# A change to a kernel

A Trainium2 kernel in raw Bass. Each change is traced through the code before it is run; then its result is given, and at the end why.

## The inputs

From the reference program:

~~~python
D_MODEL = 1024
BATCH = 1
SEQ = 1024
DEPTH = 2
DEC_BATCH = 1
DEC_SEQ = 64
PAST_LEN = 512
CHUNK = 64
HEAD_DIM = 64
SB_WIDTH = D_MODEL // 2
SB_HEADS = SB_WIDTH // HEAD_DIM
SGU_WIDTH = D_MODEL // 2
SGU_GROUPS = 8
SGU_GROUP_DIM = SGU_WIDTH // SGU_GROUPS
SGU_CHUNK = 128
QBLK = 128
IN_WIDTH = 3 * SB_WIDTH + 2 * SGU_WIDTH
MIX_WIDTH = SB_WIDTH + SGU_WIDTH
SSM_GROUP = 16
SSM_GROUPS = D_MODEL // SSM_GROUP
SSM_STATE = 64
STEP_MIN = 1e-3
STEP_MAX = 1e-1
_FFN_RAW = (8 * D_MODEL + 2) // 3
FFN_HIDDEN = ((_FFN_RAW + 255) // 256) * 256
N_AB = (DEPTH + 1) // 2
N_SSM = DEPTH // 2
RMS_EPS = 1e-6
kernel_name = 'stream_sb_gmlp_s5_step'
~~~

The reference program's inputs, by name, type and shape:

~~~text
x_prompt: float32 [1, 1024, 1024]
x_sample: float32 [1, 64, 1024]
cache_sb_k: float32 [1, 1, 512, 8, 64]
cache_sb_v: float32 [1, 1, 512, 8, 64]
state_ssm_re: float32 [1, 1, 64, 64]
state_ssm_im: float32 [1, 1, 64, 64]
norm_mix: float32 [2, 1024]
norm_ffn: float32 [2, 1024]
norm_final: float32 [1024]
ab_w_in: float32 [1, 1024, 2560]
sgu_w: float32 [1, 8, 128, 128]
sgu_b: float32 [1, 8, 128]
ab_w_out: float32 [1, 1024, 1024]
ssm_lam_re: float32 [1, 64, 64]
ssm_lam_im: float32 [1, 64, 64]
ssm_log_step: float32 [1, 64]
ssm_b_re: float32 [1, 64, 64, 16]
ssm_b_im: float32 [1, 64, 64, 16]
ssm_c_re: float32 [1, 64, 16, 64]
ssm_c_im: float32 [1, 64, 16, 64]
ssm_d: float32 [1, 1024]
ssm_w_glu: float32 [1, 1024, 2048]
ffn_w_gate: float32 [2, 1024, 2816]
ffn_w_up: float32 [2, 1024, 2816]
ffn_w_down: float32 [2, 2816, 1024]
~~~

## The kernel

This version passes the check below. Parts that the changes do not touch are left out, as marked.

~~~python
from contextlib import ExitStack
import concourse.bass as bass
from concourse import mybir
from concourse.alu_op_type import AluOpType as ALU
F32 = mybir.dt.float32
F32R = mybir.dt.float32r
ACT = mybir.ActivationFunctionType
P = 128
D = 1024
KD = D // P
SEQ, DEC = 1024, 64
T = SEQ + DEC
TILES = [(i * P, min(P, T - i * P)) for i in range((T + P - 1) // P)]
CHUNKS = [(0, 384), (384, 384), (768, 320)]
NC = len(CHUNKS)
HD = 64
# ... lines 17 to 20 left out
IN_TILES = 20
ZT = [GT, UT, GT + 1, UT + 1, GT + 2, UT + 2, GT + 3, UT + 3] + [KT + j for j in range(4)] + [QT + j for j in range(4)] + [VT + j for j in range(4)]
KIND = ["g", "u"] * 4 + ["k"] * 4 + ["q"] * 4 + ["v"] * 4
ZS = [sum(k != "u" for k in KIND[:t]) for t in range(IN_TILES)]
# ... lines 25 to 33 left out
GELU = ACT.Gelu_apprx_tanh
L = 8
NCH = T // L
CW = (L + 1) * 16
GP = 32
# ... lines 39 to 44 left out
def slot(t):
    return t % 4
def step(c, i, b):
    return c if i is None else c + i * b
def build(nc, A, O):
    with ExitStack() as ctx:
        sems = {}
        def sem(name):
            if name not in sems:
                sems[name] = ctx.enter_context(nc.semaphore(name))
            return sems[name]
# ... lines 56 to 58 left out
        def plan(off, *specs):
            got = []
            for name, shape, dt in specs:
                n = 4
                for s in shape[1:]:
                    n *= s
                assert off + n <= SIZE, (name, off + n)
                got.append(nc.alloc_sbuf_tensor_at(name, shape, dt, offset=base + off))
                off += n
# ... lines 68 to 87 stand in the diff
        assert oa <= off_g + 2 * T * 4
        ug = [ug0, ug1]
        zlo, _ = plan(off_g + 8 * P * 4, ("zlo", [P, T], F32R))
        tokkv, oa = plan(off_a, ("tokkv", [P, 2, 9, P], F32))
        assert oa <= off_a + 3 * 3072
        KCOL = T + 64 + PAST
        kS, qS, vv, esp, tz, sphi, tri, comp, identr, dnegr, ost, oa = plan(
# ... lines 95 to 97 left out
        splo, _ = plan(off_x + 4 * (2 * KCOL + 4 * 576 + 13 * P), ("splo", [P, 4, 2, 512], F32R))
        ab2, fb2, oa = plan(off_a, ("ab2", [P, 2, 512], F32), ("fb2", [P, 2, 512], F32))
        nf, nsq, oa = plan(off_w + 4 * D * 4, ("nf", [P, 2, 512], F32), ("nsq", [P, 2, 512], F32))
        msum, mrm, oa = plan(off_w + 10 * D * 4, ("msum", [P, 2, 512], F32), ("mrm", [P, 2, 512], F32))
        hA, lA, _, rh, rl, xA, mst, oa = plan(
            off_h, ("hA", [P, KD * 512], F32R), ("lA", [P, KD * 512], F32R), ("hpad", [P, 512], F32), ("rh", [P, 3, 576], F32R),
            ("rl", [P, 3, 576], F32R), ("xA", [P, KD * 512], F32), ("mst", [P, 2, 576], F32))
        assert oa <= off_x
        kA1, qA1, oa = plan(off_h + KD * T * 4, ("kA1", [P, 2, 512], F32R), ("qA1", [P, 2, 2, 512], F32R))
        assert oa <= off_h + KD * T * 4 + 6 * 576 * 4
        hB, lB, xB, oa = plan(off_x, ("hB", [P, KD * 576], F32R), ("lB", [P, KD * 576], F32R), ("xB", [P, KD * 576], F32))
        hh, hl, xh = [hA, hB], [lA, lB], [xA, xB]
        eb, bo, co_, pb, _ = plan(off_x, ("eb", [P, 2, 8, NCH], F32), ("bo", [P, 8, 2, P], F32), ("co", [P, 8, 2, CW], F32),
                                  ("pb", [P, 2, GP, L], F32))
        zt, chi, clo, _ = plan(_, ("zt", [P, 512], F32), ("chi", [P, 512], F32R), ("clo", [P, 512], F32R))
        e32, _e = plan(off_x + 2 * 8 * NCH * 4, ("e32", [P, 2, GP, 32], F32))
        assert _ <= off_g
        ct, bb, pc, sc, ek, par, pp, off_t, = plan(
            off_g + 2 * T * 4, ("ct", [P, 2, GP, 16], F32), ("bb", [P, 2, GP, 16], F32), ("pc", [P, 2, GP, L + 1], F32),
            ("sc", [P, 20, GP], F32), ("ek", [P, 2, GP, 7], F32), ("par", [P, 5, GP], F32), ("pp", [P, 5, GP], F32))
        t1, t2, _ = plan(off_t, ("t1", [P, 8 * CW], F32), ("t2", [P, 8 * CW], F32))
        assert _ <= off_end
        lt, craw, lstep, _ = plan(off_t, ("lt", [P, 5, P], F32), ("craw", [P, 2, 8, 64], F32), ("lstep", [P, 2], F32))
# ... lines 121 to 124 left out
        br0, br1, btp, kt, oa = plan(o_rest, ("br0", [P, 4, 2, P], F32), ("br1", [P, 4, 2, P], F32), ("btp", [P, 4, 2, P], F32),
                                     ("kt", [P, 8, P], F32))
        br = [br0, br1]
        hp0, oa = plan(o_rest, ("hp0", [P, KD * 512], F32))
        hp1, oa = plan(o_rest, ("hp1", [P, KD * 576], F32))
        hp = [hp0, hp1]
        o_pad, o_mst = off_h + 2 * KD * 512 * 4, off_x - 2 * 576 * 4
        p4, carry, sfin, fin, rmo, own_mark, oa = plan(
# ... lines 133 to 135 left out
        cp, oa = plan(o_mst, ("cp", [P, 4, 2, CW], F32))
        zb, oa = plan(o_mst, ("zb", [P, 2, 576], F32))
        fout, oa = plan(o_mst, ("fout", [P, 4, P], F32))
# ... lines 139 to 147 left out
        yf0, yo, oa = plan(off_h, ("yf0", [P, KD * 512], F32), ("yo", [P, 2, D], F32))
        yf1, oa = plan(off_x, ("yf1", [P, KD * 576], F32))
        yf = [yf0, yf1]
        ps = ctx.enter_context(nc.psum_tensor("ps", [P, 8, 512], F32))
        kH, kL, qH, qL = (nc.dram_tensor(n, [SB, T], F32).ap() for n in ("kH", "kL", "qH", "qL"))
# ... lines 153 to 164 left out
        epsb = cols[:, 48:49]
# ... lines 166 to 179 left out
        def load_slab(sp, t, src, i=None, b=0):
            if t >= 2:
                sp.wait_ge(sem("w_lo"), step(t - 1, i, b))
            dst = raw[:, t % 2, :]
            if len(src.shape) == 3:
                dst = dst.rearrange("p (k n) -> p k n", k=KD)
            sp.dma_start(dst, src).then_inc(sem(f"raw_loaded{t % 2}"), 16)
        def slab_hi(act, t, left=None, count=0, i=None, b=0, per=0):
            act.wait_ge(sem(f"raw_loaded{t % 2}"), step(16 * (t // 2 + 1), i, 8 * b))
            if left:
                act.wait_ge(sem(left), step(count, i, per))
            act.activation(whi[:, slot(t), :], raw[:, t % 2, :], ACT.Copy).then_inc(sem("w_hi"), 1)
        def slab_lo(pool, t, i=None, b=0):
            pool.wait_ge(sem("w_hi"), step(t + 1, i, b))
            pool.tensor_tensor(wlo[:, slot(t), :], raw[:, t % 2, :], whi[:, slot(t), :].bitcast(F32),
                               ALU.subtract).then_inc(sem("w_lo"), 1)
# ... lines 196 to 200 left out
        def eight(pe, out, s, c, ready=None):
            s0, n = CHUNKS[c]
            for k in range(KD):
                if ready:
                    ready(c, k)
# ... lines 206 to 277 stand in the diff
            return sum(TOK_OUT[TOKS[i][0]] for i in range(m % 2, m, 2))
        def tok_pe(pe, m):
            kind, j = TOKS[m]
            if m:
                pe.wait_ge(sem("kv_used"), kv_taken(m))
            if kind == "c":
                pe.wait_ge(sem("zt_loaded"), 16 * (j + 1))
                for q in range(4):
# ... lines 286 to 292 stand in the diff
                    pe.wait_ge(sem("mix_take"), 4 * NC)
                for q, (s, w) in enumerate(TILES):
                    mm = pe.transpose(ps[0:w, q // 3, (q % 3) * P:(q % 3 + 1) * P], zst[ZS[t] % 2][:, s:s + w], ident[:])
            mm.then_inc(sem("kv_mm"), 1)
        def tok_act(act, m):
            kind, j = TOKS[m]
            act.wait_ge(sem("kv_mm"), m + 1)
            if m >= 2:
                act.wait_ge(sem(f"tok_out{m % 2}"), tok_sent(m))
                if TOKS[m - 2][0] == "g":
                    act.wait_ge(sem("mix_mm"), NC * (TOKS[m - 2][1] + 1))
                elif TOKS[m - 2][0] == "c":
                    act.wait_ge(sem("c_lo"), TOKS[m - 2][1] + 1)
            if kind == "c":
                act.activation(tokkv[:, m % 2, 0:4, :], ps[:, 0, 0:512].rearrange("p (b n) -> p b n", b=4), ACT.Copy).then_inc(sem("kv_used"), 1)
                if j:
                    act.wait_ge(sem("c_out"), 32 * j)
                act.activation(chi[:], ps[:, 0, 0:512], ACT.Copy).then_inc(sem("kv_used"), 1)
                return
            f = GELU if kind == "g" else ACT.Copy
            for b, n in ((0, 3), (1, 3), (2, 2)):
                act.activation(tokkv[:, m % 2, 3 * b:3 * b + n, :], ps[:, b, 0:n * P].rearrange("p (b n) -> p b n", b=n), f
                               ).then_inc(sem("kv_used"), 1)
            act.activation(tokkv[0:DEC, m % 2, 8, :], ps[0:DEC, 2, 256:384], f).then_inc(sem("kv_used"), 1)
# ... lines 317 to 329 left out
        def cache_pool(pool, m):
# ... lines 331 to 335 left out
            pool.tensor_tensor(clo[:], tokkv[:, m % 2, 0:4, :].rearrange("p b n -> p (b n)"), chi[:].bitcast(F32), ALU.subtract
# ... lines 337 to 347 left out
        def mix_pe(pe, j):
            pe.wait_ge(sem("kv_used"), kv_taken(j + 1))
            for c in range(NC):
                for r in range(3):
                    w = TILES[3 * c + r][1]
                    for a in range(2):
                        mm = pe.matmul(ps[64 * a:64 * a + 64, c, r * P:r * P + w],
                                       tokkv[0:w, j % 2, 3 * c + r, 64 * a:64 * a + 64], wsT[0:w, 2 * j + a, 0:w],
                                       start=True, stop=True, skip_group_check=True)
                mm.then_inc(sem("mix_mm"), 1)
        def mix_act(act, j):
            for c in range(NC):
                s = NC * j + c
                n = CHUNKS[c][1]
# ... lines 362 to 364 left out
                act.activation(mg[:, s % 2, 0:n], ps[:, c, 0:n], ACT.Copy).then_inc(sem("mix_take"), 1)
        def mix_pool(pool, j):
            for c in range(NC):
                s = NC * j + c
                s0, n = CHUNKS[c]
                pool.wait_ge(sem("mix_take"), s + 1)
                if s == 0:
                    pool.wait_ge(sem("bT_loaded"), 16 * 8)
                for r in range(3):
                    w = TILES[3 * c + r][1]
# ... lines 375 to 381 stand in the diff
        def xg_free(eng):
            for n in range(3):
                eng.wait_ge(sem(f"prep_out{n}"), 64)
            eng.wait_ge(sem("p_out"), 16)
            eng.wait_ge(sem("z_stored"), 32 * 8)
            eng.wait_ge(sem("c_out"), 32 * 4)
            eng.wait_ge(sem("mix_f"), 4 * NC)
        def front_done(eng):
            eng.wait_ge(sem("acc_ready"), NC * IN_TILES)
            eng.wait_ge(sem("acc_used"), NC * IN_TILES)
# ... lines 392 to 397 left out
        for half in range(2):
            for pr in range(HEADS // 2):
                for q0, w, blocks in (((0, 512, range(3, -1, -1)),), ((512, 512, range(7, -1, -1)), (SEQ, DEC, range(4, -1, -1))))[half]:
                    blocks = list(blocks)
                    for b in blocks:
                        if q0 < SEQ:
                            off = max(0, b * P - q0)
                            units.append(dict(pr=pr, q0=q0, off=off, w=w - off, kc=b * P, diag=b * P >= q0,
                                              vb=b if half or pr % 2 == 0 else 9 + b))
                        else:
                            units.append(dict(pr=pr, q0=q0, off=0, w=w, kc=SEQ if b == 4 else T + 64 + b * P,
# ... lines 409 to 422 left out
        def kq_rows(eng, p, keys, queries, kdst, qdst, s):
# ... lines 424 to 428 left out
            for v in range(2):
                for half in range(2):
                    src = (qH, qL)[(v + half) % 2]
                    for q0, c0, n in queries:
                        eng.dma_start(qdst[64 * half:64 * half + 64, :, v, c0:c0 + n].bitcast(F32),
                                      src[rows, q0:q0 + n].rearrange("(a d) t -> d a t", a=2)).then_inc(s, 16)
# ... lines 435 to 446 left out
        def kq_sample(eng, p):
            kq_rows(eng, p, [(kH, kL, SEQ, SEQ, DEC), (cH, cL, 0, T + 64, PAST)], [(SEQ, 512, DEC)], kS, qS, sem("ks_in"))
# ... lines 449 to 512 left out
        def at_pool_make(pool):
            xg_free(pool)
            pool.memset(vv[:, 8, :], 0.0).then_inc(sem("pool"), 1)
            pool.memset(kS[:, :, T:T + 64].bitcast(F32), 0.0).then_inc(sem("pool"), 1)
# ... lines 517 to 529 left out
            pool.tensor_copy(identr[:], ident[:]).then_inc(sem("at_made"), 1)
            pool.tensor_copy(dnegr[:], dneg).then_inc(sem("at_made"), 1)
        def at_act(act, i):
# ... lines 533 to 536 left out
            if 1 <= i <= NU and units[i - 1]["last"]:
# ... lines 538 to 540 left out
                if u["half"] == 0:
                    o = u["pr"] * 512
                    act.activation(hA[:, o:o + m], ps[:, 7, 0:m], ACT.Copy).then_inc(sem("o_hi"), 1)
                else:
# ... lines 545 to 547 left out
                    act.activation(ost[:, b:b + m], ps[:, 7, 0:m], ACT.Copy).then_inc(sem("o_out"), 1)
# ... lines 549 to 567 left out
                dve.tensor_tensor(tb, tb, ps[:, 5:7, u["off"]:u["off"] + w], ALU.subtract).then_inc(sem("u_t"), 1)
# ... lines 569 to 599 left out
        def at_scores(pe, i):
# ... lines 601 to 607 left out
            for a in range(2):
# ... lines 609 to 615 left out
                mm = pe.matmul(out, k_, qt_[:, a, 1, q:q + u["w"]], start=False, stop=True)
            mm.then_inc(sem("u_z"), 1)
        def at_sums(pe, i, mat):
            u, w = units[i], units[i]["w"]
            for a in range(2):
                out = ps[:, 5 + a, u["off"]:u["off"] + w]
                for j, r in enumerate((sphi[:, i % 2, a, 0:w], splo[:, i % 4, a, 0:w])):
                    mm = pe.matmul(out, mat[:], r, start=mat is tri and u["first"] and j == 0, stop=True, skip_group_check=True)
            return mm
        def at_values(pe, i):
# ... lines 626 to 631 left out
            for a in range(2):
                out = ps[64 * a:64 * a + 64, 7, u["off"]:u["off"] + u["w"]]
                mm = pe.matmul(out, vv[:, u["vb"], 64 * a:64 * a + 64], tz[:, i % 4, a, 0:u["w"]],
# ... lines 635 to 650 left out
        G, USES, SRC, SLOTS = [], {"a": 0, "v": 0}, [], []
# ... lines 652 to 657 left out
        def group(kind, half, c, m, slabs, layer=0):
            who = "a" if kind in ("gate", "sig", "rms") else "v"
            s, n = HCH[half][c]
            G.append(dict(kind=kind, half=half, c=c, s=s, n=n, m=m, slabs=slabs, bank=len(G) % 3, who=who, no=USES[who],
                          slot=len(SLOTS), layer=layer))
# ... lines 663 to 791 left out
        for kind, layer, half, n in sequence():
# ... lines 793 to 848 left out
        for tt in range(4, 9):
# ... lines 850 to 867 left out
        for n, S in enumerate(SLOTS):
# ... lines 869 to 1177 left out
                    pe.wait_ge(sem("w_lo"), t + 1)
# ... lines 1179 to 1221 left out
            pe.wait_ge(sem("acc_used"), NC * IN_TILES)
# ... lines 1223 to 1265 left out
        def pre_pe(pe, f):
# ... lines 1267 to 1278 left out
            for j in range(4):
                for q in range(2):
                    for a in range(2):
                        r = slice(64 * a, 64 * a + 64)
                        mm = pe.matmul(ps[0:16, 5 + a, j * P:(j + 1) * P], br[f % 2][r, j, q, P - 16:P], cp[r, j, q, 0:P],
# ... lines 1284 to 1353 left out
        def s5_x_pe(pe, F):
# ... lines 1355 to 1362 left out
            for q in range(2):
                for j in range(4):
                    o = (4 * q + j) * nn if h == 0 else j * nn
                    for a in range(2):
                        mm = pe.matmul(ps[64 * a:64 * a + 64, 3 + (q if h else 0), o:o + nn],
# ... lines 1368 to 1371 left out
        def s5_y_pe(pe, F):
# ... lines 1373 to 1381 left out
            for j in range(4):
# ... lines 1383 to 1385 left out
                for q in range(2):
                    for a in range(2):
                        r = slice(64 * a, 64 * a + 64)
                        mm = pe.matmul(out[a], ca[h][r, j, q, :], sh[h][r, q, j, :], start=False, stop=q == 1)
# ... lines 1390 to 1424 left out
        def s5_z_dve(dve, F):
# ... lines 1426 to 1430 left out
            dve.scalar_tensor_tensor(yt, yt, cols[:, 40 + f:41 + f], zb[:, F % 2, 0:w], ALU.mult, ALU.add).then_inc(sem("y_f"), 1)
# ... lines 1432 to 1498 left out
        def fin_pe(pe):
            pe.wait_ge(sem("s_sh"), 2 * KD)
            pe.wait_ge(sem("e_X"), banks_of(2 * KD - 1))
            for q in range(4):
                mm = pe.transpose(ps[0:GP, 3, q * P:(q + 1) * P], fin[:, q, :], ident[:])
            mm.then_inc(sem("fin_mm"), 1)
        def fin_dve(dve):
            dve.wait_ge(sem("fin_mm"), 1)
            dve.wait_ge(sem("y_f"), 2 * KD)
            dve.tensor_copy(fout[0:GP].rearrange("p q n -> p (q n)"), ps[0:GP, 3, :]).then_inc(sem("fin_t"), 1)
        def fin_store(sp):
            sp.wait_ge(sem("fin_t"), 1)
            for q, o in enumerate(("re_p", "im_p", "re_s", "im_s")):
                sp.dma_start(O[o].rearrange("o b g p -> (o b g p)").rearrange("(j q) -> j q", q=P), fout[0:GP, q, :]).then_inc(sem("fin_out"), 16)
        def split_act(act, i):
# ... lines 1514 to 1522 left out
            act.activation(yt, yt, GELU).then_inc(sem("y_g"), 1)
# ... lines 1524 to 1535 left out
        def out_sum(pe, h):
            for tt in OUT_T[h]:
# ... lines 1538 to 1541 left out
                mm = pe.matmul(ps[0:n, 3, tt:tt + 1], msum[:, q % 2, o:o + n], ones[:, 0:1], start=True, stop=True, skip_group_check=True)
            mm.then_inc(sem("y_sum"), 1)
        def out_rows(h):
            return [(P, slice(0, 4))] if h == 0 else [(P, slice(4, 8)), (DEC, slice(8, 9))]
        def out_root(act, h):
            act.wait_ge(sem("y_sum"), h + 1)
            for n, q in out_rows(h):
                act.activation(rmo[0:n, q], ps[0:n, 3, q], ACT.Sqrt, bias=epsb[0:n, 0:1], scale=1.0 / D).then_inc(sem("y_root"), 1)
        def out_factor(dve, h):
            dve.wait_ge(sem("y_root"), 1 + 2 * h)
            for n, q in out_rows(h):
                dve.reciprocal(rmo[0:n, q], rmo[0:n, q]).then_inc(sem("y_factor"), 1)
        def out_pe(pe, tt):
            s, n = TILES[tt]
# ... lines 1556 to 1558 left out
            for b in range(2):
                if tt >= 2:
                    pe.wait_ge(sem(("yo_v", "yo_a")[b]), tt - 1)
                for f in range(4):
                    o = (4 * b + f) * w + s0
                    mm = pe.transpose(ps[0:n, 4 + (2 * tt + b) % 4, f * P:(f + 1) * P], yf[h][:, o:o + n], ident[:])
                mm.then_inc(sem("yo_mm"), 1)
        def out_take(eng, tt, b):
            s, n = TILES[tt]
# ... lines 1568 to 1572 left out
            if b:
                eng.activation(o, i, ACT.Identity, scale=r).then_inc(sem("yo_a"), 1)
            else:
                eng.tensor_scalar(o, i, r, None, ALU.mult).then_inc(sem("yo_v"), 1)
        def out_store(sp, tt):
            s, n = TILES[tt]
# ... lines 1579 to 1581 left out
        def prep_sp(sp):
            for j, (src, n) in enumerate((("ssm_lam_re", 1), ("ssm_lam_im", 2), ("state_ssm_re", 3), ("state_ssm_im", 4))):
                v = A[src].rearrange("o g p -> (o g p)" if src[0:3] == "ssm" else "o b g p -> (o b g p)")
                sp.dma_start(lt[0:GP, n, :], v.rearrange("(j q) -> j q", q=P)).then_inc(sem("par_loaded"), 16)
            sp.dma_start(lstep[0:GP, :], A["ssm_log_step"].rearrange("o (j a) -> (o j) a", a=2)).then_inc(sem("step_loaded"), 16)
            for r, src in enumerate(("ssm_c_re", "ssm_c_im")):
                sp.dma_start(craw[:, r, :, :], A[src].rearrange("o g c p -> (o g c) p").rearrange("(t q) p -> q t p", q=P)
                             ).then_inc(sem("c_loaded"), 16)
            sp.dma_start(wsr[:], A["sgu_w"][0].rearrange("g t s -> t g s")).then_inc(sem("ws_loaded"), 16)
            for j in range(4):
# ... lines 1592 to 1633 stand in the diff
                act.activation(S_step, par[:, 0, :], ACT.Exp).then_inc(sem("pa"), 1)
            elif part == 1:
                act.wait_ge(sem("pd_exp"), 1)
                act.activation(S_mag, S_lrs, ACT.Exp).then_inc(sem("pa"), 1)
                act.activation(S_r8, S_lrs, ACT.Exp, scale=float(L)).then_inc(sem("pa"), 1)
            else:
                act.wait_ge(sem("pd_ang"), 1)
                act.activation(S_sin, S_r, ACT.Sin).then_inc(sem("pa"), 1)
                act.activation(S_cos, S_rc, ACT.Sin).then_inc(sem("pa"), 1)
        def prep_dve_scalars(dve):
# ... lines 1644 to 1649 left out
            def cmul(outr, outi, ar, ai, br, bi, t1, t2):
                tt(t1, ar, br, ALU.mult)
                tt(t2, ai, bi, ALU.mult)
                tt(outr, t1, t2, ALU.subtract)
# ... lines 1654 to 1656 left out
            dve.wait_ge(sem("tables"), 2)
            dve.wait_ge(sem("pa"), 1)
            tt(S_lrs, par[:, 1, :], S_step, ALU.mult)
            dve.tensor_tensor(S_ang, par[:, 2, :], S_step, ALU.mult).then_inc(sem("pd_exp"), 1)
            dve.wait_ge(sem("pd_exp"), 1)
            own(dve.tensor_scalar(S_k, S_ang, 1.0 / TWO_PI, MAGIC, ALU.mult, ALU.add))
            own(dve.tensor_scalar(S_k, S_k, MAGIC, None, ALU.subtract))
# ... lines 1664 to 1674 left out
            for k in (1, 2, 4):
                b = [pc[:, r, :, k:k + 1].to_broadcast([P, GP, k]) for r in range(2)]
# ... lines 1677 to 1709 left out
            src = (S_cos, S_sin)
            for m in range(10):
# ... lines 1712 to 1718 left out
                src = dst
# ... lines 1720 to 1766 left out
        def prep_dve_block(dve, n):
# ... lines 1768 to 1777 left out
            if kind == 0:
# ... lines 1779 to 1785 left out
                own(cross(o_, p_, b_, v1, v2, ALU.subtract, ALU.add))
                free(dve.tensor_copy(eb[:, 0, :, P:NCH], eb[:, 0, :, 0:NCH - P]))
                dve.tensor_copy(eb[:, 1, :, P:NCH], eb[:, 1, :, 0:NCH - P]).then_inc(sem("prep_made"), 1)
            elif kind == 1:
# ... lines 1790 to 1796 left out
                cross(o_, p_, b_, v1, v2, ALU.subtract, ALU.add).then_inc(sem("prep_made"), 1)
            else:
# ... lines 1799 to 1805 left out
                cross(o_, p_, c_, v1, v2, ALU.add, ALU.subtract).then_inc(sem("prep_made"), 1)
            dve.wait_ge(sem("prep_made"), n + 1)
        def prep_pool_block(pool, n):
            kind, blk = divmod(n, 4)
            j0 = 8 * blk
            pool.wait_ge(sem("prep_made"), n + 1)
            if kind == 0:
                pool.dma_start(dE[:, :, j0:j0 + 8, :], eb[:]).then_inc(sem("prep_out0"), 16)
            elif kind == 1:
                pool.dma_start(dB[:, j0:j0 + 8, :, :], bo[:]).then_inc(sem("prep_out1"), 16)
# ... lines 1816 to 1821 stand in the diff
        block = ctx.enter_context(nc.Block())
# ... lines 1823 to 1838 stand in the diff
            sp.wait_ge(sem("n_f"), KD * NC)
            sp.dma_start(xs, x[:]).then_inc(sem("x_out"), 16)
            for t in range(4, IN_TILES + 5):
                if t < IN_TILES + 4:
                    load_slab(sp, t, in_slab(t) if t < IN_TILES else SRC[t - IN_TILES])
# ... lines 1844 to 1847 left out
                if t == IN_TILES + 2:
# ... lines 1849 to 1855 left out
        def _(pool):
            pool.memset(ident[:], 0.0).then_inc(sem("pool"), 1)
            pool.memset(cols[:, 48:49], EPS).then_inc(sem("pool"), 1)
            pool.wait_ge(sem("pool"), 2)
            pool.memset(ones[:], 1.0).then_inc(sem("consts"), 1)
            pool.affine_select(out=ident[:], in_=ident[:], compare_op=ALU.not_equal, fill=1.0, base=0, pattern=[[-1, P]],
                               channel_multiplier=1).then_inc(sem("ident_made"), 1)
            pool.memset(tri0[:], 1.0).then_inc(sem("pool"), 1)
# ... lines 1864 to 1872 stand in the diff
                hi, lo = (kH, kL) if KIND[t] == "k" else (qH, qL)
                pool.wait_ge(sem("z_hi"), n + 1)
                if n:
                    pool.wait_ge(sem("z_stored"), 32 * n)
                else:
                    pool.wait_ge(sem("mix_f"), 4 * NC)
                pool.tensor_tensor(zlo[:], zst[ZS[t] % 2][:], zhi[:].bitcast(F32), ALU.subtract).then_inc(sem("z_lo"), 1)
# ... lines 1880 to 1882 left out
            for t in range(IN_TILES):
                slab_lo(pool, t + 2)
                if 2 <= t <= 8 and t % 2 == 0:
                    mix_pool(pool, t // 2 - 1)
                if KIND[t] in "kq":
# ... lines 1888 to 1892 left out
                    cache_pool(pool, TOK_AT.index(t))
                for n in range(12):
                    if PREP_AT[n] == t:
                        prep_pool_block(pool, n)
            at_pool_make(pool)
# ... lines 1898 to 1915 stand in the diff
                    if KIND[u] in "gkv":
                        act.wait_ge(sem("kv_mm"), TOK_SLAB.index(u) + 1)
                    if KIND[u] in "kq":
# ... lines 1919 to 1933 stand in the diff
                    mix_act(act, t // 2 - 1)
                if kind in "kq":
                    n = sum(KIND[i] in "kq" for i in range(t))
                    act.wait_ge(sem("acc_used"), NC * (t + 1))
                    if n:
                        act.wait_ge(sem("z_stored"), 32 * n)
                    else:
                        act.wait_ge(sem("mix_f"), 4 * NC)
                    act.activation(zhi[:], zst[z % 2][:], ACT.Copy).then_inc(sem("z_hi"), 1)
            tok_act(act, len(TOKS) - 1)
# ... lines 1944 to 1958 stand in the diff
                prep_dve_block(dve, n)
# ... lines 1960 to 1993 stand in the diff
                    mix_pe(pe, t // 2 - 1)
            tok_pe(pe, len(TOKS) - 1)
            mid_pe(pe)
_INS = ["x_prompt", "x_sample", "cache_sb_k", "cache_sb_v", "state_ssm_re", "state_ssm_im", "norm_mix", "norm_ffn",
        "norm_final", "ab_w_in", "sgu_w", "sgu_b", "ab_w_out", "ssm_lam_re", "ssm_lam_im", "ssm_log_step", "ssm_b_re",
# ... lines 1999 to 2016 left out
~~~

## The check

Each version is built for the chip and then run in the instruction-level simulator with its race detector on. The run must end, and the outputs must be finite and agree with the reference within bounds. A version can fail by a data race, a semaphore race, a deadlock, NaN or inf, wrong values, a read of memory that it has not written, or a refusal by the build. The simulator fills memory that was never written with NaN and refuses most reads of bytes that still belong to an earlier tile.

## Change 1, to the kernel above

~~~diff
--- before.py
+++ after.py
@@ -68,20 +68,22 @@
             return got + [off]
         ident, ones, cols, off = plan(0, ("ident", [P, P], F32), ("ones", [P, P], F32), ("cols", [P, 64], F32))
         off_a = off
-        abuf, fbuf, rms, off = plan(off, ("abuf", [P, 2, 384], F32), ("fbuf", [P, 2, 384], F32), ("rms", [P, 2, 384], F32))
+        _, fbuf, rms, off = plan(off, ("apad", [P, 2, 384], F32), ("fbuf", [P, 2, 384], F32), ("rms", [P, 2, 384], F32))
         raw, off_w = plan(off, ("raw", [P, 2, D], F32))
         whi, wlo, off_h = plan(off_w, ("whi", [P, 6, D], F32R), ("wlo", [P, 6, D], F32R))
         hhi, hlo, off_x = plan(off_h, ("hhi", [P, KD * T], F32R), ("hlo", [P, KD * T], F32R))
         x, off_g = plan(off_x, ("x", [P, KD * T], F32))
         off_end = off_g + 8 * T * 4
-        xin, nrow, _ = plan(off_g, ("xin", [P, 2, D], F32), ("nrow", [P, P], F32))
+        xin, nrow, _ = plan(off_g, ("xin", [P, 4, D], F32), ("nrow", [P, P], F32))
         zst0, mg, tri0, oa = plan(off_w + 4 * D * 4, ("zst0", [P, T], F32), ("mg", [P, 2, 384], F32), ("tri0", [P, P], F32))
         assert oa <= off_w + 6 * D * 4
         zst1, bT, oa = plan(off_w + 10 * D * 4, ("zst1", [P, T], F32), ("bT", [P, 4, P], F32))
         assert oa <= off_w + 12 * D * 4
+        abuf, oa = plan(off_w + 8 * D * 4, ("abuf", [P, 8, 384], F32))
+        assert oa <= off_w + 10 * D * 4 + T * 4
         zst = [zst0, zst1]
         ug0, _ = plan(off_end, ("ug0", [P, T], F32))
-        wsr, _ = plan(off_end, ("wsr", [P, 8, P], F32))
+        wsr, _ = plan(off_w + 3 * D * 4, ("wsr", [P, 8, P], F32))
         g4, _ = plan(off_end + T * 4, ("g4", [P, 2, GP, 4], F32))
         zhi, _ = plan(off_end, ("zhi", [P, T], F32R))
         wsT, ug1, oa = plan(off_g, ("wsT", [P, 8, P], F32), ("ug1", [P, T], F32))
@@ -206,72 +208,71 @@
                 o = k * T + s0
                 mm = three(pe, out[:, 0:n], s, k * P, hhi[:, o:o + n], hlo[:, o:o + n], k == 0, k == KD - 1)
             return mm
+        FIRST = [(t, c) for c in range(NC) for t in range(2)]
+        IN_ORDER = FIRST + [(t, c) for t in range(2, IN_TILES) for c in range(NC)]
+        IN_NO = {tc: v for v, tc in enumerate(IN_ORDER)}
+        def in_done(t):
+            return IN_NO[(t, NC - 1)] + 1
         def acc(v):
             return ps[:, 4 + v % 4, :]
-        def pe_single(pe, t, i=None, b=0, ready=None):
-            pe.wait_ge(sem("w_lo"), step(t + 1, i, b))
-            for c in range(NC):
-                v = NC * t + c
-                if v >= 4:
-                    pe.wait_ge(sem("acc_used"), step(v - 3, i, NC * b))
-                eight(pe, acc(v), slot(t), c, ready).then_inc(sem("acc_ready"), 1)
+        def pe_single(pe, t, c, ready=None):
+            v = IN_NO[(t, c)]
+            pe.wait_ge(sem("w_lo"), t + 1)
+            if v >= 4:
+                pe.wait_ge(sem("acc_used"), v - 3)
+            elif v:
+                pe.wait_ge(sem("n_rt"), v)
+            else:
+                pe.wait_ge(sem("cols_made"), 1)
+            eight(pe, acc(v), slot(t), c, ready).then_inc(sem("acc_ready"), 1)
         def square(act, c, f):
             s, n = CHUNKS[c]
             e = c * KD + f
-            if e >= 2:
-                act.wait_ge(sem("sq_read"), e - 1)
-            act.activation(abuf[:, e % 2, 0:n], x[:, f * T + s:f * T + s + n], ACT.Square).then_inc(sem("n_sq"), 1)
+            if e >= 8:
+                act.wait_ge(sem("sq_read"), e - 7)
+            act.activation(abuf[:, e % 8, 0:n], x[:, f * T + s:f * T + s + n], ACT.Square).then_inc(sem("n_sq"), 1)
         def sum_pe0(pe, c):
             n = CHUNKS[c][1]
             for f in range(KD):
                 e = c * KD + f
                 pe.wait_ge(sem("n_sq"), e + 1)
-                mm = pe.matmul(ps[:, c, 0:n], ones[:], abuf[:, e % 2, 0:n], start=f == 0, stop=f == KD - 1)
+                mm = pe.matmul(ps[:, 5 + c, 0:n], ones[:], abuf[:, e % 8, 0:n], start=f == 0, stop=f == KD - 1)
                 mm.then_inc(sem("sq_read"), 1)
         def x_in(eng, c):
             last = (3, 6, 9)[c]
             eng.wait_ge(sem("xt_a"), last)
             eng.wait_ge(sem("xt_v"), last)
-        def norm_act(act):
-            def root(c):
-                n = CHUNKS[c][1]
-                act.wait_ge(sem("sq_read"), KD * (c + 1))
-                if c >= 2:
-                    act.wait_ge(sem("n_f"), KD * (c - 1))
-                act.activation(rms[:, c % 2, 0:n], ps[:, c, 0:n], ACT.Sqrt, bias=epsb[:, 0:1], scale=1.0 / D).then_inc(sem("n_rt"), 1)
-            def his(c, tiles=range(KD)):
-                s, n = CHUNKS[c]
-                for f in tiles:
-                    e = c * KD + f
-                    act.wait_ge(sem("n_f"), e + 1)
-                    act.activation(hhi[:, f * T + s:f * T + s + n], fbuf[:, e % 2, 0:n], ACT.Copy).then_inc(sem("n_hi"), 1)
-            for c in range(NC):
-                x_in(act, c)
-                for f in range(KD):
-                    square(act, c, f)
-                    if c:
-                        his(c - 1, (f,))
-                root(c)
-            his(2)
-        def norm_dve(dve):
-            for c, (s, n) in enumerate(CHUNKS):
-                dve.wait_ge(sem("n_rt"), c + 1)
-                dve.reciprocal(rms[:, c % 2, 0:n], rms[:, c % 2, 0:n]).then_inc(sem("n_rr"), 1)
-                dve.wait_ge(sem("n_rr"), c + 1)
-                for f in range(KD):
-                    e = c * KD + f
-                    if e >= 2:
-                        dve.wait_ge(sem("n_lo"), e - 1)
-                    xf, rf = x[:, f * T + s:f * T + s + n], rms[:, c % 2, 0:n]
-                    dve.scalar_tensor_tensor(fbuf[:, e % 2, 0:n], xf, cols[:, f:f + 1], rf, ALU.mult, ALU.mult).then_inc(sem("n_f"), 1)
-        def norm_pool(pool):
-            for c, (s, n) in enumerate(CHUNKS):
-                for f in range(KD):
-                    e = c * KD + f
-                    o = f * T + s
-                    pool.wait_ge(sem("n_hi"), e + 1)
-                    pool.tensor_tensor(hlo[:, o:o + n], fbuf[:, e % 2, 0:n], hhi[:, o:o + n].bitcast(F32),
-                                       ALU.subtract).then_inc(sem("n_lo"), 1)
+        def norm_root(act, c):
+            n = CHUNKS[c][1]
+            act.wait_ge(sem("sq_read"), KD * (c + 1))
+            if c >= 2:
+                act.wait_ge(sem("n_f"), KD * (c - 1))
+            act.activation(rms[:, c % 2, 0:n], ps[:, 5 + c, 0:n], ACT.Sqrt, bias=epsb[:, 0:1], scale=1.0 / D).then_inc(sem("n_rt"), 1)
+        def norm_hi(act, c, f):
+            s, n = CHUNKS[c]
+            e = c * KD + f
+            act.wait_ge(sem("n_f"), e + 1)
+            act.activation(hhi[:, f * T + s:f * T + s + n], fbuf[:, e % 2, 0:n], ACT.Copy).then_inc(sem("n_hi"), 1)
+        def norm_factor(dve, c):
+            n = CHUNKS[c][1]
+            dve.wait_ge(sem("n_rt"), c + 1)
+            dve.reciprocal(rms[:, c % 2, 0:n], rms[:, c % 2, 0:n]).then_inc(sem("n_rr"), 1)
+            dve.wait_ge(sem("n_rr"), c + 1)
+        def norm_tile(dve, c, f):
+            s, n = CHUNKS[c]
+            e = c * KD + f
+            if e >= 2:
+                dve.wait_ge(sem("n_lo"), e - 1)
+            xf, rf = x[:, f * T + s:f * T + s + n], rms[:, c % 2, 0:n]
+            dve.scalar_tensor_tensor(fbuf[:, e % 2, 0:n], xf, cols[:, f:f + 1], rf, ALU.mult, ALU.mult).then_inc(sem("n_f"), 1)
+        def norm_pool(pool, c):
+            s, n = CHUNKS[c]
+            for f in range(KD):
+                e = c * KD + f
+                o = f * T + s
+                pool.wait_ge(sem("n_hi"), e + 1)
+                pool.tensor_tensor(hlo[:, o:o + n], fbuf[:, e % 2, 0:n], hhi[:, o:o + n].bitcast(F32),
+                                   ALU.subtract).then_inc(sem("n_lo"), 1)
         def kv_taken(m):
             return sum(TOK_READS[kind] for kind, _ in TOKS[:m])
         def tok_sent(m):
@@ -286,7 +287,7 @@
                     mm = pe.transpose(ps[:, 0, q * P:(q + 1) * P], zt[:, q * P:(q + 1) * P], ident[:])
             else:
                 t = TOK_SLAB[m]
-                pe.wait_ge(sem("acc_used"), NC * (t + 1))
+                pe.wait_ge(sem("acc_used"), in_done(t))
                 if kind == "g" and j:
                     pe.wait_ge(sem("mix_take"), NC * j)
                 elif kind == "k" and j == 0:
@@ -375,7 +376,7 @@
                     m_ = mg[:, s % 2, r * P:r * P + w]
                     pool.tensor_tensor(m_, m_, bT[:, j, 0:w], ALU.add).then_inc(sem("mix_bias"), 1)
                 pool.wait_ge(sem("mix_bias"), 3 * s + 3)
-                pool.wait_ge(sem("acc_used"), NC * (2 * j + 1) + c + 1)
+                pool.wait_ge(sem("acc_used"), IN_NO[(2 * j + 1, c)] + 1)
                 pool.tensor_tensor(mg[:, s % 2, 0:n], mg[:, s % 2, 0:n], ug[j % 2][:, s0:s0 + n], ALU.mult).then_inc(sem("mix_f"), 1)
                 pool.wait_ge(sem("mix_f"), s + 1)
                 pool.dma_start(mT[(4 + j) * P:(5 + j) * P, s0:s0 + n], mg[:, s % 2, 0:n]).then_inc(sem(f"mix_sent{s % 2}"), 16)
@@ -1592,42 +1593,48 @@
                 for a in range(2):
                     sp.dma_start(bT[64 * a:64 * a + 64, j, :], A["sgu_b"][0, 2 * j + a:2 * j + a + 1, :].to_broadcast([64, P])
                                  ).then_inc(sem("bT_loaded"), 16)
+            sp.wait_ge(sem("xt_mm"), 2 * len(TILES))
             for r, src in enumerate(("ssm_b_re", "ssm_b_im")):
                 sp.dma_start(bb[:, r, :, :], A[src].rearrange("o (j a) p c -> (o a p) j c", a=2)).then_inc(sem("b_loaded"), 16)
-        def prep_pe(pe):
+        def prep_pe_first(pe):
+            pe.wait_ge(sem("xt_v"), 9)
+            pe.wait_ge(sem("xt_a"), 9)
             pe.wait_ge(sem("par_loaded"), 16 * 4)
             pe.wait_ge(sem("tables"), 1)
             for n in range(5):
-                mm = pe.transpose(ps[:, 4, 64 + n * GP:64 + (n + 1) * GP], lt[0:GP, n, :], ident[0:GP, 0:GP])
+                mm = pe.transpose(ps[:, 3, n * GP:(n + 1) * GP], lt[0:GP, n, :], ident[0:GP, 0:GP])
             mm.then_inc(sem("prep_mm"), 1)
             pe.wait_ge(sem("c_loaded"), 32)
-            for q in range(4):
-                if q == 3:
-                    pe.wait_ge(sem("tables"), 4)
-                for t in range(4):
-                    mm = pe.transpose(ps[0:64, 5 + q % 3, t * P:(t + 1) * P], craw[:, q // 2, 4 * (q % 2) + t, :], ident[:])
-                mm.then_inc(sem("prep_mm"), 1)
+            for q in range(3):
+                craw_pe(pe, q)
+        def craw_pe(pe, q):
+            for t in range(4):
+                mm = pe.transpose(ps[0:64, q % 3, t * P:(t + 1) * P], craw[:, q // 2, 4 * (q % 2) + t, :], ident[:])
+            mm.then_inc(sem("prep_mm"), 1)
+        def prep_pe_second(pe):
+            pe.wait_ge(sem("tables"), 4)
+            craw_pe(pe, 3)
             pe.wait_ge(sem("ws_loaded"), 16)
             pe.wait_ge(sem("tables"), 8)
             for g in range(8):
-                mm = pe.transpose(ps[:, 6 + g // 4, (g % 4) * P:(g % 4 + 1) * P], wsr[:, g, :], ident[:])
+                mm = pe.transpose(ps[:, 1 + g // 4, (g % 4) * P:(g % 4 + 1) * P], wsr[:, g, :], ident[:])
             mm.then_inc(sem("prep_mm"), 1)
         def prep_dve_in(dve):
             dve.wait_ge(sem("step_loaded"), 16)
             dve.tensor_copy(lt[0:GP, 0, :].rearrange("j (a p) -> j a p", a=2), lstep[0:GP, :].unsqueeze(2).to_broadcast([GP, 2, 64])
                             ).then_inc(sem("tables"), 1)
             dve.wait_ge(sem("prep_mm"), 2)
-            dve.tensor_copy(par[:], ps[:, 4, 64:64 + 5 * GP].rearrange("p (n j) -> p n j", n=5)).then_inc(sem("tables"), 1)
+            dve.tensor_copy(par[:], ps[:, 3, 0:5 * GP].rearrange("p (n j) -> p n j", n=5)).then_inc(sem("tables"), 1)
             for q in range(4):
                 dve.wait_ge(sem("prep_mm"), 3 + q)
-                v = ps[0:64, 5 + q % 3, :].rearrange("p (j a c) -> p j a c", a=2, c=16)
+                v = ps[0:64, q % 3, :].rearrange("p (j a c) -> p j a c", a=2, c=16)
                 for a in range(2):
                     dve.tensor_scalar(ct[64 * a:64 * a + 64, q // 2, 16 * (q % 2):16 * (q % 2) + 16, :], v[:, :, a, :],
                                       (1.0, -1.0)[q // 2], None, ALU.mult).then_inc(sem("tables"), 1)
             dve.wait_ge(sem("prep_mm"), 7)
             dve.wait_ge(sem("tri0_made"), 1)
             for g in range(8):
-                dve.tensor_tensor(wsT[:, g, :], ps[:, 6 + g // 4, (g % 4) * P:(g % 4 + 1) * P], tri0[:], ALU.mult).then_inc(sem("tables"), 1)
+                dve.tensor_tensor(wsT[:, g, :], ps[:, 1 + g // 4, (g % 4) * P:(g % 4 + 1) * P], tri0[:], ALU.mult).then_inc(sem("tables"), 1)
         def prep_act_scalars(act, part):
             if part == 0:
                 act.wait_ge(sem("tables"), 2)
@@ -1816,6 +1823,16 @@
             else:
                 pool.dma_start(dC[:, j0:j0 + 8, :, :], co_[:]).then_inc(sem("prep_out2"), 16)
         PREP_AT = [8, 9, 9, 10, 11, 12, 13, 14, 15, 16, 17, 18]
+        def in_evict(act, t, c):
+            s, n = CHUNKS[c]
+            v, z = IN_NO[(t, c)], ZS[t]
+            act.wait_ge(sem("acc_ready"), v + 1)
+            if KIND[t] == "u":
+                act.activation(ug[(t // 2) % 2][:, s:s + n], acc(v)[:, 0:n], GELU).then_inc(sem("acc_used"), 1)
+            elif KIND[t] == "q":
+                act.activation(zst[z % 2][:, s:s + n], acc(v)[:, 0:n], ACT.Identity, scale=HD ** -0.5).then_inc(sem("acc_used"), 1)
+            else:
+                act.activation(zst[z % 2][:, s:s + n], acc(v)[:, 0:n], ACT.Copy).then_inc(sem("acc_used"), 1)
         def in_slab(t):
             return w_in[:, :, ZT[t] * P:(ZT[t] + 1) * P]
         POOL0 = 2
@@ -1823,16 +1840,16 @@
         @block.sync
         def _(sp):
             for tt, (s, n) in enumerate(TILES):
-                if tt >= 2:
-                    sp.wait_ge(sem("xt_mm"), 2 * (tt - 1))
+                if tt >= 4:
+                    sp.wait_ge(sem("xt_mm"), 2 * (tt - 3))
                 src = xp[s:s + n, :] if tt < 8 else xd
-                sp.dma_start(xin[0:n, tt % 2, :], src).then_inc(sem(f"x_loaded{tt % 2}"), 16)
-                if tt == 0:
+                sp.dma_start(xin[0:n, tt % 4, :], src).then_inc(sem(f"x_loaded{tt % 4}"), 16)
+                if tt == 3:
                     for j, w in enumerate((A["norm_mix"][0], A["norm_mix"][1], A["norm_ffn"][0], A["norm_ffn"][1],
                                            A["norm_final"], A["ssm_d"][0])):
                         sp.dma_start(nrow[8 * j:8 * j + 8, :], w.rearrange("(f p) -> f p", p=P)).then_inc(sem("n_loaded"), 16)
-                if tt in (2, 3):
-                    load_slab(sp, tt - 2, in_slab(tt - 2))
+                if tt in (3, 5):
+                    load_slab(sp, (tt - 3) // 2, in_slab((tt - 3) // 2))
             prep_sp(sp)
             for t in range(2, 4):
                 load_slab(sp, t, in_slab(t))
@@ -1864,9 +1881,11 @@
             pool.wait_ge(sem("pool"), POOL0 + 1)
             pool.affine_select(out=tri0[:], in_=tri0[:], compare_op=ALU.is_ge, fill=0.0, base=0, pattern=[[1, P]],
                                channel_multiplier=-1).then_inc(sem("tri0_made"), 1)
-            for t in range(2):
-                slab_lo(pool, t)
-            norm_pool(pool)
+            slab_lo(pool, 0)
+            norm_pool(pool, 0)
+            slab_lo(pool, 1)
+            norm_pool(pool, 1)
+            norm_pool(pool, 2)
             def store(t):
                 n = sum(KIND[i] in "kq" for i in range(t))
                 j = ZT[t] - (KT if KIND[t] == "k" else QT)
@@ -1898,18 +1917,52 @@
             mid_pool(pool)
         @block.scalar
         def _(act):
-            for tt, (s, n) in enumerate(TILES):
+            def take(tt):
+                s, n = TILES[tt]
                 act.wait_ge(sem("xt_mm"), 2 * tt + 2)
                 act.activation(x3[:, 4:8, s:s + n], ps[:, (2 * tt + 1) % 4, :].rearrange("p (f n) -> p f n", f=4)[:, :, 0:n], ACT.Copy
                                ).then_inc(sem("xt_a"), 1)
-                if tt in (4, 5):
-                    slab_hi(act, tt - 4)
-            act.wait_ge(sem("consts"), 1)
-            norm_act(act)
-            for t in range(IN_TILES):
-                slab_hi(act, t + 2, "acc_ready" if t >= 2 else None, NC * (t - 1))
-                if t < 3:
-                    prep_act_scalars(act, t)
+            for tt in range(4):
+                take(tt)
+            x_in(act, 0)
+            for f in range(KD):
+                square(act, 0, f)
+                if f == 3:
+                    take(4)
+            slab_hi(act, 0)
+            norm_root(act, 0)
+            take(5)
+            take(6)
+            x_in(act, 1)
+            for f in range(KD):
+                square(act, 1, f)
+                norm_hi(act, 0, f)
+                if f in (1, 4):
+                    take(7 + f // 4)
+            slab_hi(act, 1)
+            norm_root(act, 1)
+            x_in(act, 2)
+            for f in range(KD):
+                square(act, 2, f)
+                norm_hi(act, 1, f)
+            norm_root(act, 2)
+            in_evict(act, 0, 0)
+            for f in range(KD):
+                norm_hi(act, 2, f)
+            slab_hi(act, 2)
+            for t, c in FIRST[1:4]:
+                in_evict(act, t, c)
+            prep_act_scalars(act, 0)
+            for t, c in FIRST[4:]:
+                in_evict(act, t, c)
+            act.wait_ge(sem("prep_mm"), 7)
+            slab_hi(act, 3)
+            prep_act_scalars(act, 1)
+            tok_act(act, 0)
+            for t in range(2, IN_TILES):
+                slab_hi(act, t + 2, "acc_ready", in_done(t - 2))
+                if t == 2:
+                    prep_act_scalars(act, 2)
                 z, kind = ZS[t], KIND[t]
                 if kind != "u" and z >= 2:
                     u = next(i for i in range(IN_TILES) if KIND[i] != "u" and ZS[i] == z - 2)
@@ -1919,15 +1972,8 @@
                         act.wait_ge(sem("z_lo"), sum(KIND[i] in "kq" for i in range(u + 1)))
                 if kind == "u" and t >= 4:
                     act.wait_ge(sem("mix_f"), NC * (t // 2 - 1))
-                for c, (s, n) in enumerate(CHUNKS):
-                    v = NC * t + c
-                    act.wait_ge(sem("acc_ready"), v + 1)
-                    if kind == "u":
-                        act.activation(ug[(t // 2) % 2][:, s:s + n], acc(v)[:, 0:n], GELU).then_inc(sem("acc_used"), 1)
-                    elif kind == "q":
-                        act.activation(zst[z % 2][:, s:s + n], acc(v)[:, 0:n], ACT.Identity, scale=HD ** -0.5).then_inc(sem("acc_used"), 1)
-                    else:
-                        act.activation(zst[z % 2][:, s:s + n], acc(v)[:, 0:n], ACT.Copy).then_inc(sem("acc_used"), 1)
+                for c in range(NC):
+                    in_evict(act, t, c)
                 if t in TOK_AT:
                     tok_act(act, TOK_AT.index(t))
                 if 2 <= t <= 8 and t % 2 == 0:
@@ -1944,15 +1990,28 @@
             mid_act(act)
         @block.vector
         def _(dve):
-            dve.wait_ge(sem("prep_mm"), 1)
-            dve.tensor_copy(cols[:, 0:48], ps[:, 4, 0:48]).then_inc(sem("cols_made"), 1)
-            for tt, (s, n) in enumerate(TILES):
+            def take(tt):
+                s, n = TILES[tt]
                 dve.wait_ge(sem("xt_mm"), 2 * tt + 1)
                 dve.tensor_copy(x3[:, 0:4, s:s + n], ps[:, (2 * tt) % 4, :].rearrange("p (f n) -> p f n", f=4)[:, :, 0:n]
                                 ).then_inc(sem("xt_v"), 1)
+            for tt in range(5):
+                take(tt)
+                if tt == 3:
+                    dve.wait_ge(sem("prep_mm"), 1)
+                    dve.tensor_copy(cols[:, 0:48], ps[:, 4, 0:48]).then_inc(sem("cols_made"), 1)
             dve.wait_ge(sem("cols_made"), 1)
+            norm_factor(dve, 0)
+            take(5)
+            for f in range(KD):
+                norm_tile(dve, 0, f)
+                if f in (0, 2, 5):
+                    take(6 + f // 2)
+            for c in range(1, NC):
+                norm_factor(dve, c)
+                for f in range(KD):
+                    norm_tile(dve, c, f)
             prep_dve_in(dve)
-            norm_dve(dve)
             prep_dve_scalars(dve)
             prep_dve_e(dve)
             for n in range(12):
@@ -1960,34 +2019,41 @@
             mid_dve(dve)
         @block.tensor
         def _(pe):
-            pe.wait_ge(sem("ident_made"), 1)
-            pe.wait_ge(sem("n_loaded"), 16 * 6)
-            pe.transpose(ps[:, 4, 0:48], nrow[0:48, :], ident[0:48, 0:48]).then_inc(sem("prep_mm"), 1)
-            for tt, (s, n) in enumerate(TILES):
-                pe.wait_ge(sem(f"x_loaded{tt % 2}"), 16 * (tt // 2 + 1))
+            def turn(tt):
+                n = TILES[tt][1]
+                pe.wait_ge(sem(f"x_loaded{tt % 4}"), 16 * (tt // 4 + 1))
                 for b in range(2):
                     if tt >= 2:
                         pe.wait_ge(sem(("xt_v", "xt_a")[b]), tt - 1)
                     for f in range(4):
-                        mm = pe.transpose(ps[:, (2 * tt + b) % 4, f * P:f * P + n], xin[0:n, tt % 2, (4 * b + f) * P:(4 * b + f + 1) * P],
+                        mm = pe.transpose(ps[:, (2 * tt + b) % 4, f * P:f * P + n], xin[0:n, tt % 4, (4 * b + f) * P:(4 * b + f + 1) * P],
                                           ident[0:n, 0:n])
                     mm.then_inc(sem("xt_mm"), 1)
-            pe.wait_ge(sem("cols_made"), 1)
-            prep_pe(pe)
-            pe.wait_ge(sem("tables"), 2)
-            pe.wait_ge(sem("tables"), 10)
-            pe.wait_ge(sem("tables"), 18)
-            pe.wait_ge(sem("xt_v"), 9)
-            pe.wait_ge(sem("xt_a"), 9)
+            pe.wait_ge(sem("ident_made"), 1)
+            for tt in range(5):
+                turn(tt)
+                if tt == 3:
+                    pe.wait_ge(sem("n_loaded"), 16 * 6)
+                    pe.transpose(ps[:, 4, 0:48], nrow[0:48, :], ident[0:48, 0:48]).then_inc(sem("prep_mm"), 1)
             pe.wait_ge(sem("consts"), 1)
             sum_pe0(pe, 0)
+            for tt in range(5, len(TILES)):
+                turn(tt)
             sum_pe0(pe, 1)
             def first_ready(c, k):
-                if (c, k) == (1, 0):
+                pe.wait_ge(sem("n_lo"), KD * c + k + 1)
+            for t, c in FIRST:
+                pe_single(pe, t, c, first_ready if t == 0 else None)
+                if (t, c) == (0, 0):
                     sum_pe0(pe, 2)
-                pe.wait_ge(sem("n_lo"), KD * c + k + 1)
-            for t in range(IN_TILES):
-                pe_single(pe, t, ready=first_ready if t == 0 else None)
+                if (t, c) == (1, 1):
+                    prep_pe_first(pe)
+            prep_pe_second(pe)
+            pe.wait_ge(sem("tables"), 18)
+            tok_pe(pe, 0)
+            for t in range(2, IN_TILES):
+                for c in range(NC):
+                    pe_single(pe, t, c)
                 if t in TOK_AT:
                     tok_pe(pe, TOK_AT.index(t))
                 if 2 <= t <= 8 and t % 2 == 0:
~~~

### Trace

1. The hunks in diff order.
 - Plans: the old `abuf` place becomes `apad`; `xin` has 4 slots; `abuf` [P,8,384] sits at off_w+8·D·4; `wsr` sits at off_w+3·D·4.
 - `IN_ORDER`, `IN_NO`, `in_done`; `pe_single` takes one (t, c); `square` and `sum_pe0` use 8 slots and banks 5, 6, 7; the norm functions are cut into pieces.
 - `tok_pe` and `mix_pool` count `acc_used` through `IN_NO`.
 - `prep_sp` waits on `xt_mm` before the `bb` load; `prep_pe` is split and moves to banks 0 to 3.
 - `in_evict` is new; sync uses `x_loaded0..3` and loads `nrow` and slabs 0 and 1 later.
 - Pool, ACT, DVE and PE bodies are interleaved anew.

2. Addresses from off_w. `whi` is 0..24576, `wlo` 24576..49152. `abuf` is 32768..45056, so it covers `wlo` slots 2 and 3 and part of `zst1` (40960..45312). `bT` starts at 45312, clear. `wsr` is 12288..16384, exactly `whi` slot 3. `zst0` starts at 16384. Both regions need order.

3. Can `wlo` slot 2 or `zst1` be written while `abuf` is read? Pool runs `slab_lo(pool, 2)` after `norm_pool(pool, 2)`, whose last wait is `n_hi` 24. That follows `n_f` 24, `n_rt` 3 and `sq_read` 24, so all reads of `abuf` are over. `zst1` is first written by slab 2 (ZS 1), later on ACT. In `square`, slot e%8 waits `sq_read` e-7, the count after the matmul of e-8. Closed.

4. Can `whi` slot 3 be overwritten before the `wsr` transposes? `prep_mm` counts: norm rows 1, `lt` 2, `craw` q=0..2 3..5, q=3 6, `wsr` 7. ACT does `act.wait_ge(sem("prep_mm"), 7)` before `slab_hi(act, 3)`. `slab_hi(act, 2)` touches slot 2 only. Closed.

5. Addresses from off_g. `xin` is 0..16384, `nrow` 16384..16896, `ct` 8704..12800, `bb` 12800..16896, `pc` from 16896; `lt` begins at 24832. The `bb` DMA overlaps `xin` slot 3 and `nrow`: it waits `xt_mm` 18, and the `nrow` transpose precedes turn(4) on PE, whose matmuls complete in program order (the Trainium skill, tensor engine). `ct` and `wsT` are written by DVE after `prep_mm` 3 and 7, later than every turn. `ug1` (4096..8448) is written at t=3. Closed.

6. `xin` reuse: tt=4 waits `xt_mm` 2, tile 0 turned; tt=8 waits 10, tile 4 turned. Each `x_loaded{tt%4}` was waited by PE before its second increment was issued, so one DMA is in flight per semaphore. Slabs 0 and 1 load at tt=3 and tt=5.

7. PSUM in the head. turn(tt) uses banks 2tt%4 and (2tt+1)%4 and waits for take(tt-2). The norm rows use bank 4; v=0 takes bank 4 after `cols_made`. Sums use 5, 6, 7; v=1, 2, 3 wait `n_rt` 1, 2, 3, the roots that read those banks. v=4 waits `acc_used` 1. No two engines meet in a bank.

8. Does the interleave close a cycle? PE: turns 0..4, sum 0, turns 5..8, sum 1. ACT: takes 0..3, squares of c=0 with take(4), slab 0, root 0, takes 5 and 6. turn(7) needs `xt_v` 6: DVE take(5) follows `norm_factor(dve, 0)`, which needs root 0, already reachable. turn(8) needs `xt_v` 7: take(6) follows `norm_tile` (0,0). ACT needs `x_in(act, 1)`, 6 and 6, met. ACT take(7) at f=1 waits 16, which needs counts 6. DVE `norm_tile` (0,2) needs `n_lo` 1, from `norm_hi` (0,0), before ACT's take(7). ACT take(8) at f=4 waits 18, needing `xt_v` 7 and `xt_a` 7, met. DVE take(8) at f=5 needs `n_lo` 4, from `norm_hi` (0,3), already past. The take indices are 6, 7, 8 and 7, 8. No cycle.

9. Middle: PE (0,0) needs `w_lo` 1 and `n_lo` 8, both independent of sum 2. Sum 2 then feeds on squares e=16..23, needing `sq_read` 9..16, all done. `norm_hi(act, 1, f)` between them needs `n_f` 9+f and `n_lo` 7 and up; Pool's `slab_lo(pool, 1)` waits `w_hi` 2, issued before root 1. Root 2 waits `n_f` 8 for `rms` slot 0. `in_evict` (0,0) needs only `acc_ready` 1. PE (1,0) has `w_lo` 2; (0,1) needs `n_lo` 16; (1,1) needs `n_rt` 3. Open.

10. `prep_pe_first` waits `tables` 1, made by DVE after all norm tiles. Could DVE need PE here? It needs `n_lo` 22, hence `norm_hi(act, 2, f)`, which ACT runs after one eviction already available. DMA feeds come from `prep_sp`, whose only wait is `xt_mm` 18. ACT then needs `raw_loaded0` 32 (load after `w_lo` 1), evicts v=1..3, and waits `tables` 2, fed by `prep_mm` 2. PE v=4 and v=5 need `acc_used` 1 and 2. Closed without a cycle.

11. Prep banks: `lt` bank 3, `craw` 0, 1, 2 after `xt_v` and `xt_a` 9. q=3 reuses bank 0 after `tables` 4 (q=0 gives 3 and 4). `wsr` uses banks 1 and 2 after `tables` 8 (q=1, 2 give 5..8). `tok_pe(pe, 0)` follows `tables` 18, which covers banks 0, 1, 2. The DVE reads use the same new columns `0:5 * GP`. ACT's part 1 waits `pd_exp`, set by DVE after `tables` 18 and `pa` 1; PE needs nothing from ACT by then beyond evictions done.

12. The ACT wait on `consts` is gone, yet `norm_root` reads `epsb`. Who orders that? Pool waits `pool` 2 (the `cols` memset), then `memset(ones)` increments `consts`; PE waits it before `sum_pe0(pe, 0)`; ACT waits `sq_read` 8. Ordered transitively.

13. Same-engine reads of x: the Trainium skill's vector page says DRAIN does not make a read-after-write safe. DVE tiles of c=0 read what DVE takes wrote; `n_rt` 1 comes after ACT's `xt_v` 3. For c=1 and 2, 6 and 9. ACT's own takes are waited through `xt_a` in `x_in`. `cols` has its own wait.

14. `tokkv` overlaps `apad`, `fbuf`, `rms`. `tok_act(act, 0)` waits `kv_mm` 1, and PE got there past `n_lo` 24, so `fbuf` and `rms` are dead.

15. Counts: `IN_NO` of (0,2) is 4, (1,2) is 5, and for t≥2 it equals 3t+c, so untouched `NC * (t + 1)` waits stay right. `in_done(t - 2)` gives 5 and 6 for slabs 4 and 5. `mix_pool` j=0 waits 2, 4, 6, matching ACT's order through `FIRST`. The slab-0 token turn is pulled out of the loop; `TOK_AT` is left out, so that its first entry is 1 cannot be read. The final call after the loop, following last slab 19, fits slab+1.

16. Weighing: no fault is found. The riskiest new access is `abuf` over `wlo` slots 2 and 3, closed by the `n_hi` 24 wait before `slab_lo(pool, 2)`; the `wsr` overlay is closed by `prep_mm` 7. Remaining doubt lies in the omitted `TOK_AT` and omitted lines. The forecast is a pass.

Verdict before the run: it passes the check (chance of passing: 87 in 100).

### Result

The version passed the check. It also gave the right result on a Trainium2 chip.

## Why change 1 passed

A near version failed with a data race:

~~~text
RaceCondition: Single-core race (core 0)
READ(wsr_70) without proper synchronization with prior op WRITE(ug0_69) which is Activation instruction #67, but this READ is only synchronized with Activation instructions through #65.
Prior Instruction I-3619 : ACT Activation wait:S[acc_ready]>=4 out=[dt.float32@ug0_69_set+384:[[1088, 128], [1, 384]]] in=[dt.float32@ps_set+3584:[[4096, 128], [1, 384]], 0, 1, 0] func=ActivationFunctionType.Gelu_apprx_tanh  update:S[acc_used]++1
[cut]
~~~

From that version to this one:

~~~diff
--- before.py
+++ after.py
@@ -84,5 +84,5 @@
         zst = [zst0, zst1]
         ug0, _ = plan(off_end, ("ug0", [P, T], F32))
-        wsr, _ = plan(off_end, ("wsr", [P, 8, P], F32))
+        wsr, _ = plan(off_w + 3 * D * 4, ("wsr", [P, 8, P], F32))
         g4, _ = plan(off_end + T * 4, ("g4", [P, 2, GP, 4], F32))
         zhi, _ = plan(off_end, ("zhi", [P, T], F32R))
@@ -1953,8 +1953,9 @@
             for t, c in FIRST[1:4]:
                 in_evict(act, t, c)
-            slab_hi(act, 3)
             prep_act_scalars(act, 0)
             for t, c in FIRST[4:]:
                 in_evict(act, t, c)
+            act.wait_ge(sem("prep_mm"), 7)
+            slab_hi(act, 3)
             prep_act_scalars(act, 1)
             tok_act(act, 0)
~~~

The easiest break is the home of `wsr`. Early in the input phase ACT evicts slab 1 into `ug0` at `off_end`, in the order of `FIRST`: v=1, 3, 5. PE transposes `wsr` only in `prep_pe_second`, after v=5.

The near version kept `wsr` at `off_end`. Its message names the write of `ug0` at element 384, waiting `acc_ready` 4: v=3, slab 1, chunk 1. Before its `wsr` read PE has waited only `acc_used` 2 (by v=5), which covers v=0 and v=1. That fits "through #65", two instructions before #67. In the kernel before the change, `prep_pe` ran before every `pe_single`, so `acc_ready` kept `ug0` unwritten.

Here `wsr` lies at `off_w + 3 * D * 4`, exactly `whi` slot 3. The first other writer there is `slab_hi(act, 3)`. It now follows `act.wait_ge(sem("prep_mm"), 7)`, the count on the last `wsr` transpose. Leaving `slab_hi(act, 3)` early with the new address would likely race too (not run).

The wait closes no cycle: PE needs `acc_used` 1 and 2, `tables` 4 and `tables` 8 for those transposes, all reachable before ACT stops.

The deciding rule comes from the code and the message: overlaid buffers used by different engines need a semaphore path from the old reader to the new writer.

The trace in hindsight. Step 4 decided it, with the `whi` slot 3 address from step 2: `prep_mm` recounts as 1, 2, 3 to 5, 6, 7. The trace never says what `wsr` moved away from, the slab 1 writes to `ug0`, though those writes are the near version's fault; it closes the risk at the new place only. Steps 7 to 11 on banks and cycles recount correctly. Step 15 rested partly on `TOK_AT`, which is left out; the run settles that the first token call matches, and that the early order of calls ends without deadlock.

To carry over. When a change moves evictions ahead of a staged buffer's read, list every buffer laid over the staging area, and for each find the semaphore count that carries the last read to the first overlapping write.
